# A change to a kernel

A Trainium2 kernel in Tile. Each change is traced through the code before it is run; then its result is given, and at the end why.

## The inputs

From the reference program:

~~~python
D_MODEL = 1024
BATCH = 1
SEQ = 512
DEPTH = 1
D_CONV = 1024
CONV_K = 31
D_RNN = 1280
LRU_HEADS = 16
LRU_BLOCK = D_RNN // LRU_HEADS
LRU_CONV_K = 4
LRU_C = 8.0
D_FF = ((int(math.ceil(8 * D_MODEL / 3)) + 255) // 256) * 256
IN_SPLITS = (2 * D_CONV, D_RNN, D_RNN, D_MODEL, D_MODEL)
D_IN = sum(IN_SPLITS)
EPS = 1e-6
kernel_name = "hybrid_conformer_conv_rglru_gated_block"
_drawn_inputs = setup_inputs
def setup_inputs(seed: int = 0) -> dict:
    key = jax.random.key(seed)
    ks = jax.random.split(key, 32)
    f32 = jnp.float32
    L = DEPTH
    def nrm(k, shape, fan_in, scale=1.0):
        return jax.random.normal(k, shape, f32) * (scale * fan_in ** -0.5)
    def small(k, shape, s=0.02):
        return jax.random.normal(k, shape, f32) * s
    x = jax.random.normal(ks[0], (BATCH, SEQ, D_MODEL), f32)
    a0 = jax.random.uniform(ks[16], (L, D_RNN), f32, 0.9, 0.999)
    lru_lambda = jnp.log(a0) - jnp.log1p(-a0)
    return {
        "x": x,
        "norm1_g": 1.0 + small(ks[1], (L, D_MODEL)),
        "w_in": nrm(ks[2], (L, D_MODEL, D_IN), D_MODEL),
        "b_in": small(ks[3], (L, D_IN)),
        "conv_dw_w": nrm(ks[4], (L, CONV_K, D_CONV), CONV_K),
        "conv_dw_b": small(ks[5], (L, D_CONV)),
        "conv_ln_g": 1.0 + small(ks[6], (L, D_CONV)),
        "conv_ln_b": small(ks[7], (L, D_CONV)),
        "conv_w_out": nrm(ks[8], (L, D_CONV, D_MODEL), D_CONV),
        "conv_b_out": small(ks[9], (L, D_MODEL)),
        "lru_conv_w": nrm(ks[10], (L, LRU_CONV_K, D_RNN), LRU_CONV_K),
        "lru_conv_b": small(ks[11], (L, D_RNN)),
        "lru_wa": nrm(ks[12], (L, LRU_HEADS, LRU_BLOCK, LRU_BLOCK), LRU_BLOCK),
        "lru_ba": small(ks[13], (L, D_RNN)),
        "lru_wx": nrm(ks[14], (L, LRU_HEADS, LRU_BLOCK, LRU_BLOCK), LRU_BLOCK),
        "lru_bx": small(ks[15], (L, D_RNN)),
        "lru_lambda": lru_lambda,
        "lru_w_out": nrm(ks[17], (L, D_RNN, D_MODEL), D_RNN),
        "w_mix_out": nrm(ks[18], (L, D_MODEL, D_MODEL), D_MODEL),
        "norm2_g": 1.0 + small(ks[19], (L, D_MODEL)),
        "ffn_w1": nrm(ks[20], (L, D_MODEL, D_FF), D_MODEL),
        "ffn_w3": nrm(ks[21], (L, D_MODEL, D_FF), D_MODEL),
        "ffn_w2": nrm(ks[22], (L, D_FF, D_MODEL), D_FF),
        "norm_f_g": 1.0 + small(ks[23], (D_MODEL,)),
    }
def setup_inputs(seed=0):
    import zlib
    import numpy as np
    out = dict(_drawn_inputs(seed))
    spreads = {}
    factors = {'norm1_g': 5.179,
     'b_in': 2.971,
     'conv_dw_b': 16.362,
     'conv_ln_g': 40.078,
     'conv_ln_b': 42.212,
     'conv_b_out': 30.379,
     'lru_conv_b': 11.073,
     'lru_ba': 41.321,
     'lru_bx': 35.742,
     'norm2_g': 16.303,
     'norm_f_g': 24.489}
    for name, (base, spread) in spreads.items():
        noise = np.random.default_rng([zlib.crc32(name.encode()), seed]).standard_normal(out[name].shape)
        drawn = base * np.exp(spread * noise) if base else spread * noise
        out[name] = __import__('jax').numpy.asarray(drawn.astype(out[name].dtype))
    for name, factor in factors.items():
        out[name] = (out[name] * factor).astype(out[name].dtype)
    return out
~~~

## The kernel

This version passes the check below.

~~~python
from contextlib import ExitStack
import concourse.bass as bass
import concourse.tile as tile
from concourse import mybir
from concourse.masks import make_identity
from concourse._compat import with_exitstack
F32 = mybir.dt.float32
F32R = mybir.dt.float32r
AF = mybir.ActivationFunctionType
ALU = mybir.AluOpType
P = 128
T = 512
D = 1024
DC = 1024
DR = 1280
DF = 2816
KC = 31
KL = 4
EPS = 1e-6
LRU_C = 8.0
NH, HB = 16, 80
NT = T // P
ND = D // P
NR = DR // P
NF = DF // P
PAIRS, SINGLES, ROWT, SHORT = 18, 24, 10, 4
RAW = 4
HL = 5
AHEAD = 4
WARM = 12
ROWS = [
    ("norm1_g", 8), ("b_in", 52), ("conv_dw_b", 8), ("conv_ln_g", 8), ("conv_ln_b", 8),
    ("conv_b_out", 8), ("lru_conv_b", 10), ("lru_ba", 10), ("lru_bx", 10),
    ("lru_lambda", 10), ("norm2_g", 8), ("lru_conv_w", 40),
    ("conv_dw_w", 248),
]
def gate_pieces():
    out = []
    for j in range(5):
        lo, hi = P * j, P * (j + 1)
        heads = range(lo // HB, (hi - 1) // HB + 1)
        main, runs, blocks = [], [], []
        at = 0 if j % 2 else 16 * j
        for h in heads:
            c0, c1 = max(lo, HB * h), min(hi, HB * (h + 1))
            main.append((c0 - lo, c1 - c0, c0 - lo, c1 - c0, h, c0 - HB * h, c0 - HB * h))
            for r0, r1 in ((HB * h, c0), (c1, HB * (h + 1))):
                if r1 > r0:
                    assert r0 // P == (r1 - 1) // P
                    runs.append((at, r1 - r0, r0 // P, r0 % P))
                    blocks.append((at, r1 - r0, c0 - lo, c1 - c0, h, r0 - HB * h, c0 - HB * h))
                    at += r1 - r0
        out.append((main, runs, blocks, at if j % 2 else 96))
    return out
@with_exitstack
def tile_block(ctx, tc, a, out):
    nc = tc.nc
    pool = lambda name, bufs, **k: ctx.enter_context(tc.tile_pool(name=name, bufs=bufs, **k))
    consts = pool("consts", 1)
    raws = pool("raws", RAW)
    hls = pool("hls", HL)
    pairs = pool("pairs", PAIRS)
    psum = pool("psum", 6, space=bass.MemoryType.PSUM)
    psum2 = pool("psum2", 2, space=bass.MemoryType.PSUM)
    def tiles(tag, bufs):
        p_ = pool(tag, bufs)
        return lambda name, dtype=F32: p_.tile([P, T], dtype, tag=tag, name=name)
    longt, rowst, shortt = tiles("long", SINGLES), tiles("rows", ROWT), tiles("short", SHORT)
    def pairt(name, dtype=F32R):
        return pairs.tile([P, 2, T], dtype, tag="pair", name=name)
    def bank(name):
        return psum.tile([P, T], F32, tag="mm", name=name)
    def bank2(name):
        return psum2.tile([P, T], F32, tag="cv", name=name)
    vec, act, pe, pool_e = nc.vector, nc.scalar, nc.tensor, nc.gpsimd
    def sub(eng, o, x, y):
        eng.tensor_tensor(out=o, in0=x, in1=y, op=ALU.subtract)
    def split_to(h, l, full, eng, copy=act.copy):
        copy(h, full)
        sub(eng, l, full, h.bitcast(F32))
        return h, l
    def split(name, full, eng, p_=None, copy=act.copy):
        p_ = p_ or pairt(name)
        return split_to(p_[:, 0, :], p_[:, 1, :], full, eng, copy)
    chunks = []
    held = {}
    emitted = [0]
    def wchunk(key, src, kt, cols, where="hl"):
        chunks.append((key, src, kt, cols, where))
    def emit_chunk():
        key, src, kt, cols, where = chunks[emitted[0]]
        emitted[0] += 1
        n = kt * cols
        raw = raws.tile([P, 1024], F32, tag="raw", name=f"raw_{key}")
        rv = raw[:, :n]
        if callable(src):
            src(raw)
        else:
            nc.sync.dma_start(rv.rearrange("p (k n) -> p k n", k=kt), src)
        if where == "hl":
            hl = hls.tile([P, 2, 1024], F32R, tag="hl", name=f"hl_{key}")
            h, l = split_to(hl[:, 0, :n], hl[:, 1, :n], rv, pool_e)
            held[key] = (h.rearrange("p (k n) -> p k n", k=kt), l.rearrange("p (k n) -> p k n", k=kt))
        else:
            held[key] = [
                split_to(longt(f"{key}h{i}", F32R), longt(f"{key}l{i}", F32R), rv[:, i * T : (i + 1) * T], pool_e)
                for i in range(2)
            ]
    def emit_to(n):
        while emitted[0] < min(len(chunks), n):
            emit_chunk()
    def weights(key):
        i = next(i for i, c in enumerate(chunks) if c[0] == key)
        emit_to(i + 1 + AHEAD)
        return held.pop(key)
    w_in = a["w_in"][0].rearrange("(k p) n -> p k n", p=P)
    def w_in_chunk(m):
        wchunk(f"in{m}", w_in[:, :, m * P : (m + 1) * P], ND, P)
    GLU, RX, RG, GA, GB = 0, 16, 26, 36, 44
    GATES = [(0, 1), (2, 3), (4,), (5, 6), (7, 8), (9,)]
    pieces = gate_pieces()
    def gate_src(js):
        def load(raw):
            pool_e.memset(raw, 0.0)
            v = raw.rearrange("p (j g e n) -> p j g e n", j=2, g=2, e=2)
            for i, j in enumerate(js):
                main, runs, blocks, rows = pieces[j % 5]
                for gi, name in enumerate(("lru_wa", "lru_wx")):
                    for ei, blk in ((0, main), (1, blocks)):
                        for r, nr, c, ncol, h, hr, hc in blk:
                            nc.sync.dma_start(v[r : r + nr, i, gi, ei, c : c + ncol], a[name][0, h + 8 * (j // 5), hr : hr + nr, hc : hc + ncol])
        return load
    def gate_chunk(i):
        wchunk(f"gate{i}", gate_src(GATES[i]), 1, 1024)
    for j in range(8):
        w_in_chunk(GLU + j)
        w_in_chunk(GLU + 8 + j)
    ORDER = [("rx", j) for j in range(6)]
    ORDER += [("g", 0), ("rx", 6), ("g", 1), ("rx", 7), ("g", 2), ("rx", 8), ("rx", 9), ("gb", 0), ("gb", 1)]
    ORDER += [("g", 3), ("g", 4), ("g", 5), ("gb", 2), ("gb", 3)] + [("rg", j) for j in range(10)]
    ORDER += [("gb", j) for j in range(4, 8)] + [("ga", j) for j in range(8)]
    for kind, j in ORDER:
        if kind == "g":
            gate_chunk(j)
        else:
            w_in_chunk({"rx": RX, "rg": RG, "gb": GB, "ga": GA}[kind] + j)
    lru_out = a["lru_w_out"][0].rearrange("(k p) n -> p k n", p=P)
    for j in range(8):
        for hf in range(2):
            wchunk(f"lo{j}_{hf}", lru_out[:, 5 * hf : 5 * hf + 5, j * P : (j + 1) * P], 5, P)
    conv_out = a["conv_w_out"][0].rearrange("(k p) n -> p k n", p=P)
    for j in range(8):
        wchunk(f"co{j}", conv_out[:, :, j * P : (j + 1) * P], ND, P)
    LAST = 4
    mix = a["w_mix_out"][0].rearrange("(k p) (o n) -> p k o n", p=P, o=1)
    for k in range(8):
        wchunk(f"mx{k}", mix[:, k, :, :], 1, D, "hl" if k < 8 - LAST else "long")
    w1 = a["ffn_w1"][0].rearrange("(k p) n -> p k n", p=P)
    w3 = a["ffn_w3"][0].rearrange("(k p) n -> p k n", p=P)
    for j in range(NF):
        wchunk(f"f1_{j}", w1[:, :, j * P : (j + 1) * P], ND, P)
        wchunk(f"f3_{j}", w3[:, :, j * P : (j + 1) * P], ND, P)
    w2 = a["ffn_w2"][0].rearrange("(k p) (o n) -> p k o n", p=P, o=1)
    for k in range(NF):
        wchunk(f"f2_{k}", w2[:, k, :, :], 1, D)
    n_rows = sum(n for _, n in ROWS)
    n_first = ROWS[0][1] + ROWS[1][1]
    par = consts.tile([P, n_rows], F32, name="par")
    row_at = lambda c: (0, c) if c < n_first else (1 + (c - n_first) // P, (c - n_first) % P)
    at, col, parts = 0, {}, []
    for name, n in ROWS:
        col[name] = at
        src = a[name]
        src = src.rearrange("l k (c p) -> (l k c) p", p=P) if len(src.shape) == 3 else src.rearrange("l (c p) -> (l c) p", p=P)
        done = 0
        while done < n:
            m = min(n - done, P - row_at(at + done)[1])
            parts.append((at + done, m, src[done : done + m, :]))
            done += m
        at += n
    rowt = [longt(f"rows{b}") for b in range(row_at(n_rows - 1)[0] + 1)]
    def load_rows(i):
        lo, m, src = parts[i]
        b, r = row_at(lo)
        nc.sync.dma_start(rowt[b][r : r + m, :P], src)
    x_nat = a["x"].rearrange("b (t p) d -> p (b t) d", p=P)
    xt = [[rowst(f"x{t}{h}") for h in range(2)] for t in range(NT)]
    def load_x(t):
        for h in range(2):
            nc.sync.dma_start(xt[t][h], x_nat[:, t, h * T : (h + 1) * T])
    eps_t = consts.tile([P, 1], F32, name="eps_t")
    vec.memset(eps_t, EPS)
    warm = consts.tile([P, 1], F32, name="warm")
    act.activation(warm, eps_t, AF.Sqrt)
    ident = consts.tile([P, P], F32, name="ident")
    make_identity(nc, ident)
    ones = consts.tile([P, P], F32, name="ones")
    vec.memset(ones, 1.0)
    wp = bank2("warm")
    for _ in range(WARM):
        pe.matmul(wp[:, :P], ones, ones, start=True, stop=True)
    first = [i for i, (lo, _, _) in enumerate(parts) if lo < n_first]
    load_x(0)
    for i in first:
        load_rows(i)
    load_x(1)
    emit_to(1)
    def rows_turned(c0, c1):
        pt = bank2(f"par_ps{c0}")
        for c in range(c0, c1, P):
            m = min(P, c1 - c)
            pe.transpose(pt[:, c - c0 : c - c0 + m], rowt[row_at(c)[0]][:m, :P], ident[:m, :m])
        vec.tensor_copy(par[:, c0:c1], pt[:, : c1 - c0])
    def pc(name, i):
        return par[:, col[name] + i : col[name] + i + 1]
    rows_turned(0, n_first)
    def mm3(ps, ws, xs):
        n = 3 * len(ws)
        i = 0
        for (wh, wl), (xh, xl) in zip(ws, xs):
            for l, r in ((wh, xh), (wh, xl), (wl, xh)):
                pe.matmul(ps, l, r, start=i == 0, stop=i == n - 1)
                i += 1
    def w_tiles(key, kt):
        h, l = weights(key)
        return [(h[:, k, :], l[:, k, :]) for k in range(kt)]
    stats = consts.tile([P, 3 * NT, 3], F32, name="stats")
    n_stats = [0]
    def rstd_of(halves, junk, between=None):
        i = n_stats[0]
        n_stats[0] += 1
        ss, r = stats[:, i, :2], stats[:, i, 2:3]
        act.activation(junk[0], halves[0], AF.Square, accum_out=ss[:, 0:1])
        vec.tensor_scalar(out=ss[:, 0:1], in0=ss[:, 0:1], scalar1=1.0 / D, scalar2=EPS, op0=ALU.mult, op1=ALU.add)
        if between:
            between()
        act.activation(junk[1], halves[1], AF.Square, accum_out=ss[:, 1:2])
        act.activation(r, ss[:, 1:2], AF.Sqrt, scale=1.0 / D, bias=ss[:, 0:1])
        vec.reciprocal(r, r)
        return r
    def turn_half(name, rows, gname, dest, hf, bk):
        cs = slice(hf * 256, hf * 256 + 256)
        for c0 in range(0, ND, 2):
            ps = bk[c0 // 2 % len(bk)](f"{name}{hf}{c0}")
            for c in (c0, c0 + 1):
                pc_ = ps[:, (c - c0) * 256 : (c - c0) * 256 + 256]
                for t in range(2):
                    src = rows[2 * hf + t][c // 4][:, (c % 4) * P : (c % 4 + 1) * P]
                    pe.transpose(pc_[:, t * P : (t + 1) * P], src, ident)
            for c in (c0, c0 + 1):
                pc_ = ps[:, (c - c0) * 256 : (c - c0) * 256 + 256]
                g = pc(gname, c)
                h, l = dest[c][:, 0, cs], dest[c][:, 1, cs]
                act.activation(h, pc_, AF.Copy, scale=g)
                vec.scalar_tensor_tensor(out=l, in0=pc_, scalar=g, in1=h.bitcast(F32), op0=ALU.mult, op1=ALU.subtract)
    def parts_of(pair_tiles, cs=slice(0, T)):
        return [(p_[:, 0, cs], p_[:, 1, cs]) for p_ in pair_tiles]
    h1p = [pairt(f"h1{c}") for c in range(ND)]
    def norm1_rows(t):
        junk = [shortt(f"n1j{t}{h}") for h in range(2)]
        r = rstd_of(xt[t], junk)
        for h in range(2):
            vec.tensor_scalar(out=xt[t][h], in0=xt[t][h], scalar1=r, scalar2=None, op0=ALU.mult)
    HALVES = [slice(0, 256), slice(256, 512)]
    EARLY = 2
    norm1_rows(0)
    norm1_rows(1)
    turn_half("tx", xt, "norm1_g", h1p, 0, [bank])
    emit_to(2)
    load_x(2)
    load_x(3)
    norm1_rows(2)
    norm1_rows(3)
    emit_to(4)
    for i in range(len(parts)):
        if i not in first:
            load_rows(i)
    early = [(m, w_tiles(f"in{m}", ND), bank(f"z{m}")) for j in range(EARLY) for m in (GLU + j, GLU + 8 + j)]
    for i, (m, ws, ps) in enumerate(early):
        if i == 2:
            turn_half("tx", xt, "norm1_g", h1p, 1, [bank2, bank])
            rows_turned(n_first, n_rows)
        mm3(ps[:, HALVES[0]], ws, parts_of(h1p, HALVES[0]))
    for m, ws, ps in early:
        mm3(ps[:, HALVES[1]], ws, parts_of(h1p, HALVES[1]))
    h1 = parts_of(h1p)
    lam = par[:, col["lru_lambda"] : col["lru_lambda"] + NR]
    sm = consts.tile([P, 6, NR], F32, name="sm")
    ab, e, s, s2, po, c4 = (sm[:, i, :] for i in range(6))
    vec.tensor_scalar(out=e, in0=lam, scalar1=-1.0, scalar2=None, op0=ALU.mult)
    vec.tensor_tensor(out=ab, in0=lam, in1=e, op=ALU.max)
    vec.tensor_scalar(out=c4, in0=e, scalar1=0.0, scalar2=None, op0=ALU.max)
    act.activation(e, ab, AF.Exp, scale=-1.0)
    vec.tensor_scalar(out=s, in0=e, scalar1=2.0, scalar2=None, op0=ALU.add)
    vec.reciprocal(s, s)
    vec.tensor_tensor(out=s, in0=s, in1=e, op=ALU.mult)
    vec.tensor_tensor(out=s2, in0=s, in1=s, op=ALU.mult)
    n_terms = 9
    vec.tensor_scalar(out=po, in0=s2, scalar1=1.0 / (2 * n_terms - 1), scalar2=1.0 / (2 * n_terms - 3), op0=ALU.mult, op1=ALU.add)
    for k in range(n_terms - 3, -1, -1):
        vec.tensor_tensor(out=po, in0=po, in1=s2, op=ALU.mult)
        vec.tensor_scalar(out=po, in0=po, scalar1=1.0 / (2 * k + 1), scalar2=None, op0=ALU.add)
    vec.tensor_tensor(out=po, in0=po, in1=s, op=ALU.mult)
    vec.scalar_tensor_tensor(out=c4, in0=po, scalar=2.0, in1=c4, op0=ALU.mult, op1=ALU.add)
    c8 = consts.tile([P, NR], F32, name="c8")
    vec.tensor_scalar(out=c8, in0=c4, scalar1=-LRU_C / 2, scalar2=None, op0=ALU.mult)
    vec.tensor_scalar(out=c4, in0=c4, scalar1=-LRU_C / 4, scalar2=None, op0=ALU.mult)
    bh = consts.tile([P, 2, NR], F32, name="bh")
    for g, name in enumerate(("lru_ba", "lru_bx")):
        vec.tensor_scalar(out=bh[:, g, :], in0=par[:, col[name] : col[name] + NR], scalar1=0.5, scalar2=None, op0=ALU.mult)
    def b_in(m):
        return pc("b_in", m)
    ready = {m: ps for m, _, ps in early}
    def in_mm(m):
        if m in ready:
            return ready.pop(m)
        ws = w_tiles(f"in{m}", ND)
        ps = bank(f"z{m}")
        mm3(ps, ws, h1)
        return ps
    u = []
    un = []
    def dw(c, s):
        return pc("conv_dw_w", (KC - 1 - s) * 8 + c)
    def beside():
        tot = None
        for c0 in range(0, 8, 2):
            while len(u) < c0 + 2:
                yield
            cs = (c0, c0 + 1)
            acc = {}
            for c in cs:
                acc[c] = bank2(f"cv{c}")
                act.activation(acc[c], u[c], AF.Identity, scale=dw(c, 0), bias=pc("conv_dw_b", c))
            for s in range(1, KC):
                for c in cs:
                    vec.scalar_tensor_tensor(out=acc[c][:, s:], in0=u[c][:, : T - s], scalar=dw(c, s), in1=acc[c][:, s:], op0=ALU.mult, op1=ALU.add)
                    yield
            for c in cs:
                act.copy(u[c], acc[c])
                yield
        uc = u
        def column_mean(name, tot, scale):
            ps = bank2(f"{name}p")
            pe.matmul(ps, ones, tot, start=True, stop=True)
            o = rowst(f"{name}m")
            act.activation(o, ps, AF.Copy, scale=scale)
            return o
        tot = rowst("lnmt")
        vec.tensor_tensor(out=tot, in0=uc[0], in1=uc[1], op=ALU.add)
        for c in range(2, 8):
            yield
            vec.tensor_tensor(out=tot, in0=tot, in1=uc[c], op=ALU.add)
        yield
        mean = column_mean("lnm", tot, 1.0 / DC)
        yield
        tot = rowst("lnvt")
        for c in range(8):
            sub(vec, uc[c], uc[c], mean)
            q = tot if c == 0 else shortt(f"sq{c}")
            act.activation(q, uc[c], AF.Square)
            yield
            if c:
                vec.tensor_tensor(out=tot, in0=tot, in1=q, op=ALU.add)
                yield
        rs = column_mean("lnv", tot, 1.0 / DC)
        act.activation(rs, rs, AF.Sqrt, bias=eps_t)
        vec.reciprocal(rs, rs)
        for _ in range(5):
            yield
        for c in range(8):
            vec.tensor_tensor(out=uc[c], in0=uc[c], in1=rs, op=ALU.mult)
            yield
            act.activation(uc[c], uc[c], AF.Silu, scale=pc("conv_ln_g", c), bias=pc("conv_ln_b", c))
            un.append(split(f"un{c}", uc[c], vec))
            yield
    side = beside()
    def run_beside(n):
        for _ in range(n):
            next(side, None)
    for j in range(8):
        pv = in_mm(GLU + j)
        if j > 1:
            run_beside(6)
        pg = in_mm(GLU + 8 + j)
        sg = shortt(f"sg{j}")
        act.activation(sg, pg, AF.Sigmoid, bias=b_in(GLU + 8 + j))
        uj = longt(f"u{j}")
        vec.scalar_tensor_tensor(out=uj, in0=pv, scalar=b_in(GLU + j), in1=sg, op0=ALU.add, op1=ALU.mult)
        u.append(uj)
        run_beside(6)
    xb, xbp = [], []
    def rx(j):
        ps = in_mm(RX + j)
        z = shortt(f"rx{j}")
        act.activation(z, ps, AF.Identity, bias=b_in(RX + j))
        o = longt(f"xb{j}")
        lw = lambda s: pc("lru_conv_w", (KL - 1 - s) * NR + j)
        act.activation(o, z, AF.Identity, scale=lw(0), bias=pc("lru_conv_b", j))
        for s in range(1, KL):
            vec.scalar_tensor_tensor(out=o[:, s:], in0=z[:, : T - s], scalar=lw(s), in1=o[:, s:], op0=ALU.mult, op1=ALU.add)
        xb.append(o)
        p_ = pairt(f"xb{j}")
        split(f"xb{j}", o, vec, p_, vec.tensor_copy)
        xbp.append(p_)
        ext_in(j)
    ext = {}
    def ext_in(i):
        g5, i5 = i - i % 5, i % 5
        for j5 in range(5):
            for at_, nr, tl, r0 in pieces[j5][1]:
                if tl == i5:
                    key = (g5, j5 if j5 % 2 else 0)
                    if key not in ext:
                        ext[key] = pairt(f"ext{g5}{key[1]}")
                    nc.sync.dma_start(ext[key][at_ : at_ + nr, :, :].bitcast(F32), xbp[i][r0 : r0 + nr, :, :].bitcast(F32))
    hs = xb
    def gates(i):
        js = GATES[i]
        hv, lv = (v.rearrange("p o (j g e n) -> p (o j) g e n", j=2, g=2, e=2) for v in weights(f"gate{i}"))
        for q, j in enumerate(js):
            j5 = j % 5
            rows = pieces[j5][3]
            et = ext[(j - j5, j5 if j5 % 2 else 0)]
            xp = parts_of([xbp[j]]) + [(et[:rows, 0, :], et[:rows, 1, :])]
            th = []
            for g in range(2):
                ps = bank(f"g{j}_{g}")
                mm3(ps, [(hv[:, q, g, 0, :], lv[:, q, g, 0, :]), (hv[:rows, q, g, 1, :], lv[:rows, q, g, 1, :])], xp)
                t_ = (shortt if g else rowst)(f"th{j}_{g}")
                act.activation(t_, ps, AF.Tanh, scale=0.5, bias=bh[:, g, j : j + 1])
                th.append(t_)
            E = rowst(f"ea{j}")
            act.activation(E, th[0], AF.Exp, scale=c8[:, j : j + 1], bias=c8[:, j : j + 1])
            act.activation(th[0], th[0], AF.Tanh, scale=c4[:, j : j + 1], bias=c4[:, j : j + 1])
            vec.scalar_tensor_tensor(out=E, in0=E, scalar=1.0, in1=th[0], op0=ALU.add, op1=ALU.mult)
            vec.scalar_tensor_tensor(out=th[0], in0=E, scalar=2.0, in1=E, op0=ALU.add, op1=ALU.mult)
            vec.scalar_tensor_tensor(out=xb[j], in0=th[1], scalar=1.0, in1=xb[j], op0=ALU.add, op1=ALU.mult)
            vec.tensor_scalar(out=E, in0=E, scalar1=1.0, scalar2=None, op0=ALU.add)
            rec.append((j, E, th[0]))
    rec = []
    def recur():
        for _, _, m2 in rec:
            act.activation(m2, m2, AF.Sqrt, scale=-0.25)
        for j, A, mu in rec:
            vec.tensor_tensor(out=mu, in0=xb[j], in1=mu, op=ALU.mult)
            vec.tensor_tensor_scan(xb[j], A, mu, 0.0, op0=ALU.mult, op1=ALU.add)
        rec.clear()
    sgb, sga = [None] * 8, [None] * 8
    def sig(base, j, dest, name):
        ps = in_mm(base + j)
        dest[j] = longt(f"{name}{j}")
        act.activation(dest[j], ps, AF.Sigmoid, bias=b_in(base + j))
    y = []
    def rg(j):
        ps = in_mm(RG + j)
        gl = shortt(f"gl{j}")
        act.activation(gl, ps, AF.Gelu_apprx_tanh, bias=b_in(RG + j))
        vec.tensor_tensor(out=gl, in0=hs[j], in1=gl, op=ALU.mult)
        y.append(split(f"y{j}", gl, pool_e))
    for kind, j in ORDER:
        if kind == "rx":
            rx(j)
            run_beside(3)
        elif kind == "g":
            gates(j)
            run_beside(1)
            if j % 3 == 2:
                recur()
        elif kind == "rg":
            rg(j)
            run_beside(5)
        elif kind == "gb":
            sig(GB, j, sgb, "sgb")
            run_beside(7)
        else:
            sig(GA, j, sga, "sga")
            run_beside(7)
    for j in range(8):
        ws = w_tiles(f"lo{j}_0", 5) + w_tiles(f"lo{j}_1", 5)
        ps = bank(f"yb{j}")
        mm3(ps, ws, y)
        vec.tensor_tensor(out=sgb[j], in0=ps, in1=sgb[j], op=ALU.mult)
        run_beside(8)
    yb = sgb
    run_beside(1000)
    m = []
    for j in range(8):
        ws = w_tiles(f"co{j}", ND)
        ps = bank(f"ya{j}")
        mm3(ps, ws, un)
        o = sga[j]
        vec.scalar_tensor_tensor(out=o, in0=ps, scalar=pc("conv_b_out", j), in1=o, op0=ALU.add, op1=ALU.mult)
        vec.tensor_tensor(out=o, in0=o, in1=yb[j], op=ALU.add)
        m.append(split(f"m{j}", o, vec))
    def token_banks(name):
        return [[(bank if t < 3 else bank2)(f"{name}{t}{h}") for h in range(2)] for t in range(NT)]
    def token_mm(po_, n_k, k, x_, w_, t, h):
        xh, xl = (v[:, t * P : (t + 1) * P] for v in x_[k])
        wh, wl = w_[h]
        for i, (l_, r_) in enumerate(((xh, wh), (xh, wl), (xl, wh))):
            pe.matmul(po_[t][h], l_, r_, start=k == 0 and i == 0, stop=k == n_k - 1 and i == 2)
    def w_halves(key):
        w_ = weights(key)
        if isinstance(w_, list):
            return w_
        return [tuple(v[:, 0, h * T : (h + 1) * T] for v in w_) for h in range(2)]
    x2 = [[rowst(f"x2{t}{h}") for h in range(2)] for t in range(NT)]
    for t in range(NT):
        for h in range(2):
            nc.sync.dma_start(x2[t][h], x_nat[:, t, h * T : (h + 1) * T])
    pm = token_banks("mx")
    for k in range(8 - LAST):
        w_ = w_halves(f"mx{k}")
        for t in range(NT):
            for h in range(2):
                token_mm(pm, 8, k, m, w_, t, h)
    wm = [w_halves(f"mx{k}") for k in range(8 - LAST, 8)]
    h2p = [pairt(f"h2{c}") for c in range(ND)]
    xs = []
    def mix_rows(t):
        for h in range(2):
            for i in range(LAST):
                token_mm(pm, 8, 8 - LAST + i, m, wm[i], t, h)
            vec.tensor_tensor(out=x2[t][h], in0=pm[t][h], in1=x2[t][h], op=ALU.add)
        sc = [longt(f"xs{t}{h}") for h in range(2)]
        r = rstd_of(x2[t], sc)
        for h in range(2):
            vec.tensor_scalar(out=sc[h], in0=x2[t][h], scalar1=r, scalar2=None, op0=ALU.mult)
        xs.append(sc)
    for t in range(3):
        mix_rows(t)
    turn_half("th", xs, "norm2_g", h2p, 0, [bank])
    mix_rows(3)
    g = []
    def ffn_out(j, p1, p3):
        s_ = shortt(f"si{j}")
        act.activation(s_, p1, AF.Silu)
        vec.tensor_tensor(out=s_, in0=s_, in1=p3, op=ALU.mult)
        if j < PAIRS - ND:
            g.append(split(f"gg{j}", s_, vec))
        else:
            g.append(split_to(longt(f"gg{j}h", F32R), longt(f"gg{j}l", F32R), s_, vec))
    wf = [(w_tiles(f"f1_{j}", ND), w_tiles(f"f3_{j}", ND)) for j in range(EARLY)]
    pf = [(bank(f"f1_{j}"), bank(f"f3_{j}")) for j in range(EARLY)]
    for hf in range(2):
        if hf:
            turn_half("th", xs, "norm2_g", h2p, 1, [bank2])
        for j in range(EARLY):
            for w_, p_ in zip(wf[j], pf[j]):
                mm3(p_[:, HALVES[hf]], w_, parts_of(h2p, HALVES[hf]))
    h2 = parts_of(h2p)
    for j in range(EARLY):
        ffn_out(j, *pf[j])
    for j in range(EARLY, NF):
        p1, p3 = bank(f"f1_{j}"), bank(f"f3_{j}")
        mm3(p1, w_tiles(f"f1_{j}", ND), h2)
        mm3(p3, w_tiles(f"f3_{j}", ND), h2)
        ffn_out(j, p1, p3)
    gf = pairt("gf", F32)
    nc.sync.dma_start(gf.rearrange("p a n -> p (a n)"), a["norm_f_g"].partition_broadcast(P))
    po_ = token_banks("o")
    for k in range(NF - LAST):
        w_ = w_halves(f"f2_{k}")
        for t in range(NT):
            for h in range(2):
                token_mm(po_, NF, k, g, w_, t, h)
    wl_ = [w_halves(f"f2_{k}") for k in range(NF - LAST, NF)]
    o_nat = out.rearrange("b (t p) d -> p (b t) d", p=P)
    for t in range(NT):
        def sums(h):
            for i in range(LAST):
                token_mm(po_, NF, NF - LAST + i, g, wl_[i], t, h)
            vec.tensor_tensor(out=x2[t][h], in0=po_[t][h], in1=x2[t][h], op=ALU.add)
        o = [shortt(f"of{t}{h}") for h in range(2)]
        def between():
            vec.tensor_tensor(out=x2[t][0], in0=x2[t][0], in1=gf[:, 0, :], op=ALU.mult)
            sums(1)
        sums(0)
        r = rstd_of(x2[t], o, between)
        act.activation(o[0], x2[t][0], AF.Copy, scale=r)
        vec.scalar_tensor_tensor(out=o[1], in0=x2[t][1], scalar=r, in1=gf[:, 1, :], op0=ALU.mult, op1=ALU.mult)
        for h in range(2):
            nc.sync.dma_start(o_nat[:, t, h * T : (h + 1) * T], o[h])
_INS = [
    "x", "norm1_g", "w_in", "b_in", "conv_dw_w", "conv_dw_b", "conv_ln_g", "conv_ln_b",
    "conv_w_out", "conv_b_out", "lru_conv_w", "lru_conv_b", "lru_wa", "lru_ba", "lru_wx",
    "lru_bx", "lru_lambda", "lru_w_out", "w_mix_out", "norm2_g", "ffn_w1", "ffn_w3", "ffn_w2",
    "norm_f_g",
]
_OUTS = [((1, T, D), "float32")]
def kernel(**inputs):
    import numpy as _np
    import concourse.bacc as _bacc
    import concourse.tile as _tile
    from concourse import mybir as _mybir
    from concourse.bass_utils import run_bass_kernel_spmd as _run
    nc = _bacc.Bacc("TRN2", target_bir_lowering=False, num_devices=1)
    arrays, args = {}, {}
    for name in _INS:
        arr = _np.ascontiguousarray(inputs[name])
        arrays[f"in_{name}_dram"] = arr
        args[name] = nc.dram_tensor(f"in_{name}_dram", arr.shape, _mybir.dt.from_np(arr.dtype), kind="ExternalInput").ap()
    outs = [
        nc.dram_tensor(f"out_{i}_dram", shape, _mybir.dt.from_np(_np.dtype(dtype)), kind="ExternalOutput").ap()
        for i, (shape, dtype) in enumerate(_OUTS)
    ]
    with _tile.TileContext(nc) as tc:
        tile_block(tc, args, outs[0])
    r = _run(nc, [arrays], core_ids=[0])
    return r.results[0]["out_0_dram"]
~~~

## The check

Each version is built for the chip and then run in the instruction-level simulator with its race detector on. The run must end, and the outputs must be finite and agree with the reference within bounds. A version can fail by a data race, a semaphore race, a deadlock, NaN or inf, wrong values, a read of memory that it has not written, or a refusal by the build. The simulator fills memory that was never written with NaN and refuses most reads of bytes that still belong to an earlier tile. Tile gives a tile its slot at its first write; tiles of one tag take their slots in the order in which the code first writes them, while other ready work may be reordered; a deadlock over slots is found when the kernel is built.

## Change 1, to the kernel above

~~~diff
--- before.py
+++ after.py
@@ -204,7 +204,6 @@
     for i in first:
         load_rows(i)
     load_x(1)
-    emit_to(1)
     def rows_turned(c0, c1):
         pt = bank2(f"par_ps{c0}")
         for c in range(c0, c1, P):
@@ -213,14 +212,15 @@
         vec.tensor_copy(par[:, c0:c1], pt[:, : c1 - c0])
     def pc(name, i):
         return par[:, col[name] + i : col[name] + i + 1]
-    rows_turned(0, n_first)
-    def mm3(ps, ws, xs):
+    def mm3(ps, ws, xs, lo_last=False):
         n = 3 * len(ws)
         i = 0
-        for (wh, wl), (xh, xl) in zip(ws, xs):
-            for l, r in ((wh, xh), (wh, xl), (wl, xh)):
-                pe.matmul(ps, l, r, start=i == 0, stop=i == n - 1)
-                i += 1
+        three = [((wh, xh), (wh, xl), (wl, xh)) for (wh, wl), (xh, xl) in zip(ws, xs)]
+        if lo_last:
+            three = [q[:2] for q in three] + [q[2:] for q in three]
+        for l, r in (q for qs in three for q in qs):
+            pe.matmul(ps, l, r, start=i == 0, stop=i == n - 1)
+            i += 1
     def w_tiles(key, kt):
         h, l = weights(key)
         return [(h[:, k, :], l[:, k, :]) for k in range(kt)]
@@ -263,26 +263,38 @@
             vec.tensor_scalar(out=xt[t][h], in0=xt[t][h], scalar1=r, scalar2=None, op0=ALU.mult)
     HALVES = [slice(0, 256), slice(256, 512)]
     EARLY = 2
-    norm1_rows(0)
-    norm1_rows(1)
-    turn_half("tx", xt, "norm1_g", h1p, 0, [bank])
-    emit_to(2)
-    load_x(2)
-    load_x(3)
-    norm1_rows(2)
-    norm1_rows(3)
-    emit_to(4)
-    for i in range(len(parts)):
-        if i not in first:
-            load_rows(i)
-    early = [(m, w_tiles(f"in{m}", ND), bank(f"z{m}")) for j in range(EARLY) for m in (GLU + j, GLU + 8 + j)]
-    for i, (m, ws, ps) in enumerate(early):
-        if i == 2:
-            turn_half("tx", xt, "norm1_g", h1p, 1, [bank2, bank])
-            rows_turned(n_first, n_rows)
-        mm3(ps[:, HALVES[0]], ws, parts_of(h1p, HALVES[0]))
-    for m, ws, ps in early:
-        mm3(ps[:, HALVES[1]], ws, parts_of(h1p, HALVES[1]))
+    EARLY_IN = [(GLU + j + 8 * o) for j in range(EARLY) for o in range(2)]
+    early = []
+    def early_mm(i, hf):
+        m = EARLY_IN[i]
+        if hf == 0:
+            early.append((m, w_tiles(f"in{m}", ND), bank(f"z{m}")))
+        _, ws, ps = early[i]
+        mm3(ps[:, HALVES[hf]], ws, parts_of(h1p, HALVES[hf]), lo_last=hf == 0)
+    ET = mybir.EngineType
+    with tc.manual_schedule(engines={ET.PE, ET.Activation, ET.DVE}):
+        norm1_rows(0)
+        norm1_rows(1)
+        rows_turned(0, n_first)
+        emit_to(1)
+        turn_half("tx", xt, "norm1_g", h1p, 0, [bank])
+        emit_to(2)
+        load_x(2)
+        load_x(3)
+        norm1_rows(2)
+        norm1_rows(3)
+        emit_to(4)
+        for i in range(len(parts)):
+            if i not in first:
+                load_rows(i)
+        early_mm(0, 0)
+        early_mm(1, 0)
+        turn_half("tx", xt, "norm1_g", h1p, 1, [bank2, bank])
+        early_mm(2, 0)
+        early_mm(3, 0)
+        rows_turned(n_first, n_rows)
+        for i in range(4):
+            early_mm(i, 1)
     h1 = parts_of(h1p)
     lam = par[:, col["lru_lambda"] : col["lru_lambda"] + NR]
     sm = consts.tile([P, 6, NR], F32, name="sm")
~~~

### Trace

1. The diff, in its order.
 - Hunk 1 removes `emit_to(1)` from before `rows_turned` is defined.
 - Hunk 2 removes the early call `rows_turned(0, n_first)` and gives `mm3` a `lo_last` option that changes the order of its matmuls within one PSUM group.
 - Hunk 3 replaces the `early` list by `EARLY_IN` and `early_mm(i, hf)`. It interleaves the weight requests (tags `raw`, `hl`), the banks (`mm`, `cv`) and the two `turn_half` calls. It wraps the region in `tc.manual_schedule(engines={ET.PE, ET.Activation, ET.DVE})`.

2. `lo_last`. For ws of length 8, `three` holds 8 triples. With the flag it becomes 8 pairs followed by 8 singles, 16 + 8 = 24 matmuls, and n = 24. `start` falls on i = 0 and `stop` on i = 23. The same 24 products are summed, so only rounding order differs. Without the flag the order is unchanged.

3. Do the two halves of one bank disturb each other? `z0` columns 0:256 finish all 24 matmuls in `early_mm(0, 0)` before `early_mm(0, 1)` opens columns 256:512 with `start`. The Trainium skill's PSUM page says that the first matmul's flag clears bits over the whole 2 KiB bank, not data. The first half receives no further adds, so its sums stay.

4. `par` before use: `turn_half(..., 0, ...)` reads `pc("norm1_g", c)`, columns 0..7. `rows_turned(0, n_first)` copies columns 0..59 and now stands before it in the block. Its source `rowt[0]` is loaded by `load_rows(i)` for `first` before the block. The second call covers columns 60..427, 368 columns, which fit one bank. Its first consumers are `lam` and what follows, after the block. No unwritten read arises.

5. PSUM slots in the new order, `mm` with 6 and `cv` with 2. `warm` and `par_ps0` take `cv`. Half 0 of `turn_half` takes four `mm` tiles, each finished by the ACT and DVE reads that come with it. Then come `z0` and `z8`. Half 1 alternates `cv`, `mm`, `cv`, `mm`, then `z1` and `z9`. In `mm`, at most four z banks plus two turning banks are live, six in all. Within one `turn_half` call the readers of a bank come right after its transposes in code order, so a fixed order does not block there.

6. `short` slots: `norm1_rows` takes two junk tiles per t, eight in all over 4 slots. Each junk tile is only written by one ACT Square, so tiles 5 to 8 wait for ACT instructions that are earlier in ACT's own order. That closes.

7. Weight slots, by hand. The chunk list begins in0, in8, in1, in9, in2, in10, in3, in11, at indices 0 to 7. `HL = 5` and `AHEAD = 4`. `EARLY_IN` evaluates to [0, 8, 1, 9], the keys at indices 0, 1, 2, 3.
 - `emit_to(1)`, `emit_to(2)` and `emit_to(4)` write the `hl` tiles of in0, in8, in1, in9: four slots.
 - `early_mm(0, 0)` calls `weights("in0")`, which runs `emit_to(0 + 1 + 4)` and emits in2: the fifth slot.
 - `early_mm(1, 0)` calls `weights("in8")`, which runs `emit_to(1 + 1 + 4)` and emits in10: a sixth `hl` tile, for which one of the five must be released.

8. Which of the five can be released at that point? in0 is read by `early_mm(0, 0)` and again by `early_mm(0, 1)`, since `early[i]` keeps ws. in8, in1 and in9 are likewise read again in `for i in range(4): early_mm(i, 1)`, and in2 is read only in the later `in_mm(GLU + 2)`. A tile's release depends on all its accessors, so the earliest possible release is after the last matmul of `early_mm(0, 1)`.

9. What does `early_mm(0, 1)` need? Its moving operands are `parts_of(h1p, HALVES[1])`. Their high parts are written by `act.activation(h, pc_, AF.Copy, scale=g)` in the second `turn_half`, on ACT. The low parts come from DVE, which also reads that h.

10. Which engine fills the sixth tile? `emit_chunk` calls `split_to(hl[:, 0, :n], hl[:, 1, :n], rv, pool_e)` with the default `copy=act.copy`. The first write of in10's `hl` tile is therefore an ACT instruction, traced inside `early_mm(1, 0)`, ahead of `turn_half("tx", xt, "norm1_g", h1p, 1, ...)`.

11. Could the scheduler place that copy later, as it may in the version before? There, chunks in10, in3 and in11 were also requested before the second `turn_half`, but ACT work was free to be reordered. The copy could stay pending while the ready `turn_half` activations went on. The new block names `ET.Activation`. The printed lines do not define `manual_schedule`; its name and arguments say that the named engines keep the written order. The raw DMA and the Pool subtract lie outside the set, but the blocking copy does not.

12. With ACT kept in written order the cycle closes. ACT's in10 copy waits for a free `hl` slot. The slot waits for PE's `early_mm(0, 1)`. PE waits for h1p's second half. That half waits for ACT instructions behind the in10 copy. No other `hl` tile has its last read before this point. `early_mm(2, 0)` and `early_mm(3, 0)` add requests for in3 and in11 and free nothing.

13. Raw slots as a cross-check: `RAW = 4`, and each raw tile is released after its copy and subtract. in10's raw tile reuses in8's slot, which is free by then. Raw is not the limit; `hl` is.

14. Weighing. The arithmetic, the PSUM use and the reads hold up. The fault is the sixth `hl` tile against five slots, with its ACT copy pinned ahead of the ACT work that would free one. It holds on every schedule which honours the block, and a cycle over slots is found when the kernel is built. The forecast is a deadlock. The remaining doubt is whether `manual_schedule` holds ACT strictly to the written order.

Verdict before the run: it deadlocks (chance of passing: 7 in 100).

### Result

The version deadlocked.

~~~text
DeadlockException: Deadlock detected!
Tile hl_in10_280 (needed by I-281, InstTensorCopy from kernel.py::79) is waiting for a slot of tag 'hl' of pool 'hls' (bufs=5); all of that tag's slots are held by hl_in0_159, hl_in1_227, hl_in2_250, hl_in8_200, hl_in9_232.
Tile par_ps60_404 (needed by I-405, InstMatmult from kernel.py::211) is waiting for a slot of tag 'cv' of pool 'psum2' (bufs=2); all of that tag's slots are held by tx10_308, tx14_326.
Tile raw_in12_592 (needed by I-593, InstDMACopy from kernel.py::99) is waiting for a slot of tag 'raw' of pool 'raws' (bufs=4); all of that tag's slots are held by raw_in10_278, raw_in11_374, raw_in3_344, raw_in4_556.
If the tiles on a line above must be live at the same time, raise bufs= for their tag or give some of them another tag.
  line 620, in kernel: with _tile.TileContext(nc) as tc:
~~~

## Trying a fix

Steps 7 to 12 found it: `hl_in10_280` is the sixth tile against bufs=5, and its ACT copy precedes the second `turn_half`. The `cv` and `raw` lines follow from that. The early requests must stop at five chunks; SBUF has no room for more slots.

~~~diff
--- before.py
+++ after.py
@@ -110,7 +110,7 @@
         while emitted[0] < min(len(chunks), n):
             emit_chunk()
-    def weights(key):
+    def weights(key, ahead=AHEAD):
         i = next(i for i, c in enumerate(chunks) if c[0] == key)
-        emit_to(i + 1 + AHEAD)
+        emit_to(i + 1 + ahead)
         return held.pop(key)
     w_in = a["w_in"][0].rearrange("(k p) n -> p k n", p=P)
@@ -222,6 +222,6 @@
             pe.matmul(ps, l, r, start=i == 0, stop=i == n - 1)
             i += 1
-    def w_tiles(key, kt):
-        h, l = weights(key)
+    def w_tiles(key, kt, ahead=AHEAD):
+        h, l = weights(key, ahead)
         return [(h[:, k, :], l[:, k, :]) for k in range(kt)]
     stats = consts.tile([P, 3 * NT, 3], F32, name="stats")
@@ -269,5 +269,5 @@
         m = EARLY_IN[i]
         if hf == 0:
-            early.append((m, w_tiles(f"in{m}", ND), bank(f"z{m}")))
+            early.append((m, w_tiles(f"in{m}", ND, AHEAD - i), bank(f"z{m}")))
         _, ws, ps = early[i]
         mm3(ps[:, HALVES[hf]], ws, parts_of(h1p, HALVES[hf]), lo_last=hf == 0)
~~~

All four early requests now call `emit_to(5)`, so in2 takes the fifth slot. `in_mm(GLU + 2)` later emits in10, in3, in11 and in4, whose four slots come from in0, in8, in1 and in9, all last read inside the block. Six `mm` banks and two `cv` banks suffice, and no memory is added. What remains is a hidden fault in the fixed order of the three engines; a pass is likely. Chance of passing: 90 in 100.

The patched version passed the check.

The run confirms that stopping the early requests at five chunks cures the fault; it was not run on a chip. It gives up the early requests for in10, in3 and in11, which now follow the block. Another place to mend, untested, is to emit them inside the block after the second `turn_half`, so that in10's ACT copy no longer stands ahead of its activations.

## Why change 1 failed

A tile gets its slot at its first write, as the check states, and keeps it until its last accessor, as Tile releases tiles. So an engine held to written order must not have a fill that needs a slot ahead of its own work on which that slot's release depends. The old kernel made the same requests before the second `turn_half`, but had no `manual_schedule`, so ready ACT work could pass the waiting copy.

On a chip. The build stops while the instructions are being ordered, so no program exists and nothing reaches a chip.

The trace in hindsight. The forecast was right, and steps 7 to 12 decided it. The pass of the patched version bears them out: with the requests capped at five chunks and the same fixed order of engines, the build finds no cycle.

Step 11 inferred the meaning of `manual_schedule` from its name and arguments, since its definition is not printed; the deadlock supports that reading. Step 13 is borne out too: in10's raw tile did get a slot, as `raw_in10_278` is a holder. The trace did not mention the `cv` and `raw` waits that appear downstream in the message.

To carry over. When a change pins the order of an engine that also fills prefetched tiles, count the tiles of that tag still to be read at each prefetch. Then check that a fill needing one more slot is not written ahead of the same engine's work on which the slot's release depends.
